# A change to a kernel

A Trainium2 kernel in Tile. Each change is traced through the code before it is run; then its result is given, and at the end why.

## The inputs

From the reference program:

~~~python
D_MODEL = 1024
BATCH = 1
SEQ = 1024
DEPTH = 1
GLA_HEADS = 4
GLA_DK = D_MODEL // 2 // GLA_HEADS
GLA_DV = D_MODEL // GLA_HEADS
GLA_RANK = 16
GLA_GATE_NORM = 16.0
GDN_HEADS = 8
GDN_DK = D_MODEL // GDN_HEADS
GDN_DV = D_MODEL // GDN_HEADS
CONV_K = 4
CHUNK = 64
D_FF = 4 * D_MODEL
EPS = 1e-6
GLA_QK = GLA_HEADS * GLA_DK
GLA_V = GLA_HEADS * GLA_DV
GDN_QK = GDN_HEADS * GDN_DK
GDN_V = GDN_HEADS * GDN_DV
GDN_CONV_DIM = 2 * GDN_QK + GDN_V
IN_WIDTHS = (GLA_QK, GLA_QK, GLA_V, GLA_V, GLA_RANK,
             GDN_CONV_DIM, GDN_V, GDN_HEADS, GDN_HEADS,
             D_MODEL, D_MODEL)
IN_DIM = 2 * GLA_QK + 2 * GLA_V + GLA_RANK + GDN_CONV_DIM + GDN_V + 2 * GDN_HEADS + 2 * D_MODEL
kernel_name = 'hybrid_gla_gdn_gated_merge_block'
_drawn_inputs = setup_inputs
def setup_inputs(seed: int = 0) -> dict:
    key = jax.random.key(seed)
    ks = jax.random.split(key, 24)
    L, D = DEPTH, D_MODEL
    f32 = jnp.float32
    def nrm(k, shape, scale):
        return jax.random.normal(k, shape, f32) * scale
    def gain(k, n):
        return 1.0 + 0.02 * jax.random.normal(k, (L, n), f32)
    dt = jnp.exp(jax.random.uniform(ks[13], (L, GDN_HEADS), f32, np.log(1e-3), np.log(1e-1)))
    return {
        'x': jax.random.normal(ks[0], (BATCH, SEQ, D), f32),
        'c': jax.random.normal(ks[1], (BATCH, D), f32),
        'ada_w': nrm(ks[2], (L, D, 6 * D), D ** -0.5),
        'ada_b': nrm(ks[3], (L, 6 * D), 0.02),
        'pre_mix_w': gain(ks[4], D),
        'post_mix_w': gain(ks[5], D),
        'pre_mlp_w': gain(ks[6], D),
        'post_mlp_w': gain(ks[7], D),
        'w_in': nrm(ks[8], (L, D, IN_DIM), D ** -0.5),
        'gla_w_lr': nrm(ks[9], (L, GLA_RANK, GLA_QK), GLA_RANK ** -0.5),
        'gla_b_lr': nrm(ks[10], (L, GLA_QK), 0.1),
        'gla_onorm_w': gain(ks[11], GLA_DV),
        'gdn_conv_w': nrm(ks[12], (L, CONV_K, GDN_CONV_DIM), CONV_K ** -0.5),
        'gdn_a_log': jnp.log(jax.random.uniform(ks[14], (L, GDN_HEADS), f32, 1.0, 16.0)),
        'gdn_dt_bias': dt + jnp.log(-jnp.expm1(-dt)),
        'gdn_onorm_w': gain(ks[15], GDN_DV),
        'w_branch_gla': nrm(ks[16], (L, GLA_V, D), GLA_V ** -0.5),
        'w_branch_gdn': nrm(ks[17], (L, GDN_V, D), GDN_V ** -0.5),
        'w_out': nrm(ks[18], (L, D, D), D ** -0.5),
        'mlp_w1': nrm(ks[19], (L, D, D_FF), D ** -0.5),
        'mlp_w2': nrm(ks[20], (L, D_FF, D), D_FF ** -0.5),
    }
def setup_inputs(seed=0):
    import zlib
    import numpy as np
    out = dict(_drawn_inputs(seed))
    spreads = {}
    factors = {'pre_mix_w': 3.241,
     'post_mix_w': 4.996,
     'pre_mlp_w': 19.06,
     'post_mlp_w': 24.034,
     'gla_onorm_w': 31.208,
     'gdn_onorm_w': 32.409,
     'gla_b_lr': 3.012}
    for name, (base, spread) in spreads.items():
        noise = np.random.default_rng([zlib.crc32(name.encode()), seed]).standard_normal(out[name].shape)
        drawn = base * np.exp(spread * noise) if base else spread * noise
        out[name] = __import__('jax').numpy.asarray(drawn.astype(out[name].dtype))
    for name, factor in factors.items():
        out[name] = (out[name] * factor).astype(out[name].dtype)
    return out
~~~

## The kernel

This version passes the check below. Parts that the changes do not touch are left out, as marked.

~~~python
from contextlib import ExitStack, nullcontext
import concourse.bass as bass
import concourse.tile as tile
from concourse import mybir
from concourse.masks import make_identity
from concourse._compat import with_exitstack
F32 = mybir.dt.float32
F32R = mybir.dt.float32r
I32 = mybir.dt.int32
U32 = mybir.dt.uint32
AF = mybir.ActivationFunctionType
ALU = mybir.AluOpType
PSUM = bass.MemoryType.PSUM
DRAM = bass.MemoryType.DRAM
D = 1024
S = 1024
NT = 8
EPS = 1e-6
C_AQ, C_AK, C_AV, C_AG, C_LR = 0, 512, 1024, 2048, 3072
C_DQ, C_DK, C_DV, C_DG, C_BETA, C_DA, C_MA, C_MD = 3088, 4112, 5136, 6160, 7184, 7192, 7200, 8224
N4, NWT, NHD, NSL = 30, 8, 4, 2
class InOrder:
    def __init__(self, tc, engine):
        self.tc, self.engine, self.strict, self.last = tc, engine, False, None
    def __getattr__(self, name):
        fn = getattr(self.engine, name)
        if not self.strict:
            return fn
        def call(*args, **kw):
            with self.tc.issue_after(self.last) if self.last else nullcontext():
                r = fn(*args, **kw)
            self.last = r.ins
            return r
        return call
@with_exitstack
def block_kernel(ctx: ExitStack, tc: tile.TileContext, x, c, ada_w, ada_b, pre_mix_w, post_mix_w,
# ... lines 37 to 42 left out
    cp = ctx.enter_context(tc.tile_pool(name="cp", bufs=1))
    sm = ctx.enter_context(tc.tile_pool(name="sm", bufs=3))
    w4 = ctx.enter_context(tc.tile_pool(name="w4", bufs=1))
    rp = ctx.enter_context(tc.tile_pool(name="rp", bufs=2))
    pm = ctx.enter_context(tc.tile_pool(name="pm", bufs=2, space=PSUM))
    pa = ctx.enter_context(tc.tile_pool(name="pa", bufs=4, space=PSUM))
    dr = ctx.enter_context(tc.tile_pool(name="dr", bufs=1, space=DRAM))
    V, A, G, T = engines = [InOrder(tc, e) for e in (nc.vector, nc.scalar, nc.gpsimd, nc.tensor)]
    DMA, ST = nc.sync, nc.scalar
    uid, last = [0], {}
    def nm(p):
        uid[0] += 1
        return f"{p}{uid[0]}"
    tag_bufs = {"w4": N4, "wt": NWT, "hd": NHD, "sl": NSL}
    def t4(shape=(128, 1024), dt=F32, p="t", tag="w4"):
        return w4.tile(list(shape), dt, tag=tag, name=nm(p), bufs=tag_bufs[tag])
    def pmt():
        return pm.tile([128, 1024], F32, tag="pm", name=nm("pm"))
    def pat(shape=(128, 512)):
        return pa.tile(list(shape), F32, tag="pa", name=nm("pa"))
    def dump(name, src, dst=None):
        if dbg and name in dbg:
            DMA.dma_start(dbg[name] if dst is None else dst(dbg[name]), src)
    def rsqrt(v, n):
        if n == 64:
            r, t = t4((128, n), p="rs"), t4((128, n), p="rt")
        else:
            r, t = small(n, "rs"), small(n, "rt")
        V.tensor_scalar(t.bitcast(I32), v.bitcast(I32), 1, None, ALU.logical_shift_right)
        V.tensor_scalar(r.bitcast(I32), t.bitcast(I32), -1.0, float(0x5F3759DF), ALU.mult, ALU.add)
        V.tensor_scalar(v, v, -0.5, None, ALU.mult)
        for _ in range(3):
            if n == 1:
                V.scalar_tensor_tensor(t, r, r, v, ALU.mult, ALU.mult)
            else:
                V.tensor_mul(t, r, r)
                V.tensor_mul(t, t, v)
            last["rs"] = V.scalar_tensor_tensor(r, t, 1.5, r, ALU.add, ALU.mult).ins
        return r
    def small(n, p="s", bufs=3, dt=F32):
        return sm.tile([128, n], dt, tag=f"{p}{n}", name=nm(p), bufs=bufs)
    def silu_half(y):
        t = t4(p="si")
        A.activation(t, y, AF.Tanh)
        V.scalar_tensor_tensor(y, t, 1.0, y, ALU.add, ALU.mult)
        return y
    def silu_twice(ps):
        t = t4(p="si")
        A.activation(t, ps, AF.Tanh, scale=0.5)
        for h_ in (slice(0, 512), slice(512, 1024)):
            last["ev"] = V.scalar_tensor_tensor(t[:, h_], t[:, h_], 1.0, ps[:, h_], ALU.add, ALU.mult).ins
        return t
    def sigmoid(dst, src, eng):
        A.activation(dst, src, AF.Tanh, scale=0.5)
        eng.tensor_scalar(dst, dst, 0.5, 0.5, ALU.mult, ALU.add)
# ... lines 98 to 112 left out
        for dst, src in smalls[2 * i:2 * i + 2]:
            with tc.issue_after(last["ld"]):
                last["ld"] = DMA.dma_start(dst, src).ins
    ident = cp.tile([128, 128], F32, name="ident")
    make_identity(nc, ident)
    onesR = cp.tile([128, 128], F32R, name="onesR")
# ... lines 119 to 122 left out
    raw_lba = rp.tile([128, 8, 32], F32, tag="raw", name=nm("raw"))
    vcol = cp.tile([128, 79], F32, name="vcol")
    ccol = cp.tile([128, 96], F32, name="ccol")
    def ada_acc(acc, off, col0, n=256):
        raw = rp.tile([128, 8, n], F32, tag="raw", name=nm("araw"))
        DMA.dma_start(raw, ada_w[:, col0:col0 + n].rearrange("(k p) c -> p k c", p=128))
        a = acc[:, off:off + n]
        V.tensor_scalar(a, raw[:, 0, :], sc[:, 0:1], None, ALU.mult)
        for k in range(1, 8):
            V.scalar_tensor_tensor(a, raw[:, k, :], sc[:, k:k + 1], a, ALU.mult, ALU.add)
    sh1 = cp.tile([128, 8], F32, name="sh1")
    am1 = cp.tile([128, 8], F32, name="am1")
    sh2 = cp.tile([128, 8], F32, name="sh2")
    am2 = cp.tile([128, 8], F32, name="am2")
    bm1 = cp.tile([128, 8], F32, name="bm1")
    def load_w(w, c0, n=256):
        raw = rp.tile([128, 8, n], F32, tag="raw", name=nm("raw"))
        last["dma"] = DMA.dma_start(raw, w[:, c0:c0 + n].rearrange("(k p) c -> p k c", p=128)).ins
        return raw
    for e in engines:
        e.strict = True
    ssq = cp.tile([128, 8], F32, name="ssq")
    sc = cp.tile([128, 8], F32, name="sc")
    sct = cp.tile([128, 8], F32, name="sct")
    def x_norm(g):
        for i in (2 * g, 2 * g + 1):
            A.activation(t4(p="jk"), xs[i], AF.Square, accum_out=ssq[:, i:i + 1])
        v = small(2, "xv")
        V.tensor_scalar(v, ssq[:, 2 * g:2 * g + 2], 1.0 / D, EPS, ALU.mult, ALU.add)
        r = rsqrt(v, 2)
        for i in range(2):
            (V if i and g == 3 else G).tensor_scalar(xs[2 * g + i], xs[2 * g + i], r[:, i:i + 1], 1.0, ALU.mult, ALU.mult)
    x_norm(0)
    ps = pat()
    T.transpose(ps[:, :79], vt, ident[:79, :79])
    T.transpose(ps[:, 128:224], cvt, ident[:96, :96])
    V.tensor_copy(vcol, ps[:, :79])
    V.tensor_scalar(ccol, ps[:, 128:224], 0.5, None, ALU.mult)
# ... lines 161 to 170 left out
    def ada_load(p):
        for kp in range(4):
            r_ = araw[(p, kp)] = t4((128, 2, 2, 256), p="araw", tag=("hd" if p == 0 else ("sl", "wt")[kp // 2] if p == 1 else "w4"))
            for s_ in range(2):
                with tc.issue_after(last["ld"]):
                    last["ld"] = DMA.dma_start(
                        r_[:, :, s_, :], ada_w[kp * 256:(kp + 1) * 256, s_ * 1024 + p * 256:s_ * 1024 + (p + 1) * 256]
                        .rearrange("(k p) c -> p k c", p=128)).ins
# ... lines 179 to 185 left out
    KPE = (0, 2, 2, 1)
    WARM = 14
    accs, pcol = {}, {}
    def ada_pe(p):
        pcol[p] = [pat()[:, 0:1] for _ in range(4)]
        for k in range(KPE[p]):
            for i, o_ in enumerate(pcol[p]):
                T.matmul(o_, araw[(p, k // 2)][:, k % 2, i // 2, (i % 2) * 128:(i % 2 + 1) * 128], sc[:, k:k + 1],
                         start=(k == 0), stop=False)
# ... lines 195 to 211 left out
    xT = [t4(p="xT") for _ in range(8)]
    banks = [pat() for _ in range(4)]
    for _ in range(2):
        ps = pmt()
        banks += [ps[:, 0:512], ps[:, 512:1024]]
    for i in range(4):
        for d in range(8):
            T.transpose(banks[d][:, i * 128:(i + 1) * 128], xs[i][:, d * 128:(d + 1) * 128], ident)
    for d in range(8):
        A.copy(xT[d][:, :512], banks[d])
    ada_part(0)
    for d0 in (0, 4):
        banks = [pat() for _ in range(4)]
        for i in range(4):
            for d in range(4):
                T.transpose(banks[d][:, i * 128:(i + 1) * 128], xs[4 + i][:, (d0 + d) * 128:(d0 + d + 1) * 128], ident)
        for d in range(4):
            if d0 and d % 2:
                V.tensor_copy(xT[d0 + d][:, 512:], banks[d])
            else:
                A.copy(xT[d0 + d][:, 512:], banks[d])
    ada_load(2)
    ada_load(3)
    hH, hL, hs = [None] * 8, [None] * 8, [None] * 8
    def ada_fin(p):
        if p == 0:
            ps = pat()
            pcol[p] = [ps[:, i:i + 1] for i in range(4)]
        for i, o_ in enumerate(pcol[p]):
            T.matmul(o_, accs[p][:, i // 2, (i % 2) * 128:(i % 2 + 1) * 128], ones[:, 0:1], start=(KPE[p] == 0), stop=True)
        for i, o_ in enumerate(pcol[p]):
            d = slice(2 * p + i % 2, 2 * p + i % 2 + 1)
            if i < 2:
                V.tensor_tensor(sh1[:, d], o_, adab[:, d], ALU.add)
            else:
                V.scalar_tensor_tensor(am1[:, d], o_, premix[:, d], bm1[:, d], ALU.mult, ALU.add)
    def modulate(p):
        def h(E, dst, d):
            if E is A:
                A.activation(dst, xT[d], AF.Identity, scale=am1[:, d:d + 1], bias=sh1[:, d:d + 1])
            else:
                E.tensor_scalar(dst, xT[d], am1[:, d:d + 1], sh1[:, d:d + 1], ALU.mult, ALU.add)
        d0, d1 = 2 * p, 2 * p + 1
        for d in (d0, d1):
            hH[d], hL[d], hs[d] = t4(dt=F32R, p="hH"), t4(dt=F32R, p="hL"), t4(p="h")
            h(A, hH[d], d)
        for d in (d1, d0) if p < 3 else (d0, d1):
# ... lines 259 to 262 left out
    def rhs_full(H, L):
        def get(k, hf, lo):
            t = L[k] if lo else H[k]
            return t[:, hf * 512:(hf + 1) * 512]
        return get
    h_rhs = rhs_full(hH, hL)
    clock = [0]
    agenda = []
    def at(dt, fn):
        agenda.append((clock[0] + dt, len(agenda) + uid[0] * 100000, fn))
        agenda.sort(key=lambda e: e[:2])
        uid[0] += 1
    def run_due():
        while agenda and agenda[0][0] <= clock[0]:
            fn = agenda.pop(0)[2]
            with tc.issue_after(last["pe"]):
                fn()
    def tick():
        clock[0] += 1
        run_due()
    def flush():
        while agenda:
            tick()
    def conv_w_tile(raw_ap, shape, tag="wt", E=G):
        wH = t4(shape, F32R, "wH", tag)
        wL = t4(shape, F32R, "wL", tag)
        A.copy(wH, raw_ap)
        E.tensor_tensor(wL, raw_ap, wH.bitcast(F32), ALU.subtract)
        return wH, wL
    def load_raw(w, c0, n=256):
        return raws0.pop(c0, None) or load_w(w, c0, n)
    def mm3(ps_ap, wh, wl, xh, xl, first, end):
        T.matmul(ps_ap, wh, xh, start=first, stop=False)
        T.matmul(ps_ap, wh, xl, start=False, stop=False)
        last["pe"] = T.matmul(ps_ap, wl, xh, start=False, stop=end).ins
    def dense_k(ps, wH, wL, rhs, k):
        for (wt, lo) in ((wH, 0), (wH, 1), (wL, 0)):
            for hf in range(2):
                last["pe"] = T.matmul(ps[:, hf * 512:(hf + 1) * 512], wt[:, k, :], rhs(k, hf, lo),
                                      start=(k == 0 and wt is wH and lo == 0), stop=(k == 7 and wt is wL)).ins
# ... lines 303 to 309 left out
    def splits():
        for w, c0, n, kt in plan:
            raw = load_raw(w, c0, n)
            if kt == 4:
                yield [conv_w_tile(raw[:, 4 * i:4 * i + 4, :], (128, 4, 256)) for i in range(2)]
            else:
                for i in range(n // 128):
                    yield conv_w_tile(raw[:, :, i * 128:(i + 1) * 128], (128, 8, 128))
        yield None
    ahead = [splits(), None]
    def next_w():
        cur = ahead[1] or next(ahead[0])
        ahead[1] = next(ahead[0])
        return cur
    def dense_b(rhs):
        wH, wL = next_w()
        ps = pmt()
        for k in range(8):
            dense_k(ps, wH, wL, rhs, k)
            tick()
        return ps
    def dense_n(n, rhs):
        for _ in range(n):
            yield dense_b(rhs)
    def first_tiles():
        wS = t4((128, 8, 64), F32R, "wS", "wt")
        A.copy(wS[:, :, 0:32], raw_lba)
        G.tensor_tensor(wS[:, :, 32:64], raw_lba, wS[:, :, 0:32].bitcast(F32), ALU.subtract)
        raw = load_raw(w_in, C_DK)
        wH, wL = [t4((128, 8, 128), F32R, "w0", "wt") for _ in range(2)]
        A.copy(wH, raw)
        pl, pk = pmt(), pmt()
        def mm(k, lo, parts="lk"):
            for part in parts:
                for hf in range(2):
                    hs_ = slice(hf * 512, (hf + 1) * 512)
                    st, sp, r_ = k == 0 and lo == 0, k == 7 and lo == 1, h_rhs(k, hf, lo)
                    if part == "l":
                        T.matmul(pl[:64, hs_], wS[:, k, :], r_, start=st, stop=sp)
                        continue
                    last["pe"] = T.matmul(pk[:, hs_], wH[:, k, :], r_, start=st, stop=False).ins
                    if lo:
                        last["pe"] = T.matmul(pk[:, hs_], wL[:, k, :], h_rhs(k, hf, 0), start=False, stop=sp).ins
        ada_fin(0)
        warm = pat()
        for _ in range(WARM):
            T.transpose(warm[:, :128], ident, ident)
        ada_pe(1)
        ada_part(1)
# ... lines 359 to 384 left out
        sb2 = t4((64, 1024), p="lb2")
        A.copy(sb2, pl[0:64, :])
        V.tensor_copy(sb[0:32], sb2[32:64])
        V.tensor_add(sb[0:32], sb[0:32], sb2[0:32])
# ... lines 389 to 391 left out
    ba_d = dr.tile([2, 8, 1024], F32, name="ba_d")
    gc_d = dr.tile([8, 1024], F32, name="gc_d")
    be_d = dr.tile([8, 1024], F32, name="be_d")
    dec_d = dr.tile([64], F32, name="dec_d")
    betaC = cp.tile([128, 64], F32, name="betaC")
    rbC = cp.tile([128, 64], F32, name="rbC")
    nbrC = cp.tile([128, 64], F32, name="nbrC")
    gcC = cp.tile([128, 64], F32, name="gcC")
    ksC = cp.tile([128, 64], F32, name="ksC")
    beC = cp.tile([128, 64], F32, name="beC")
    decB = cp.tile([128, 64], F32, name="decB")
    def gates_small(sb):
        ST.dma_start(ba_d[0], sb[16:24, :])
        ST.dma_start(ba_d[1], sb[24:32, :])
        with tc.issue_after(last["ev"]):
            V.tensor_copy(lrS[0:32], sb[0:32])
# ... lines 408 to 415 left out
        def sb64(p):
            used[0] += 1
            return tmp64[:, used[0] - 1, :]
        bt, at = sb64("bt"), sb64("at")
        DMA.dma_start(bt, ba_d[0].rearrange("h (t q) -> (h t) q", q=128))
        DMA.dma_start(at, ba_d[1].rearrange("h (t q) -> (h t) q", q=128))
        al = cp.tile([64, 1], F32, name="al")
        dtb = cp.tile([64, 1], F32, name="dtb")
# ... lines 424 to 433 left out
        A.activation(e, e, AF.Exp, scale=-1.0)
# ... lines 435 to 449 left out
        dec = cp.tile([64, 1], F32, name="dec")
        A.activation(dec, gc[:, 127:128], AF.Exp)
        with nc.allow_non_contiguous_dma(reason="tiny"):
            ST.dma_start(dec_d.rearrange("(r u) -> r u", u=1), dec)
        ST.dma_start(gc_d.rearrange("h (t q) -> (h t) q", q=128), gc)
        DMA.dma_start(decB, dec_d.partition_broadcast(128))
        ps = pat()
        for i, src in enumerate((beta, gc, kse)):
            T.transpose(ps[:, i * 64:(i + 1) * 64], src, ident[:64, :64])
        V.tensor_copy(betaC, ps[:, 0:64])
        V.tensor_copy(gcC, ps[:, 64:128])
        V.tensor_copy(ksC, ps[:, 128:192])
        A.activation(beC, gcC, AF.Exp)
        dump("beta", beta)
        dump("gc", gc)
        yield
    kT_d = [dr.tile([128, 1024], F32, name=f"kT_d{h}") for h in range(8)]
    kt_d = [dr.tile([128, 1024], F32, name=f"kt_d{h}") for h in range(8)]
    a21_d = [dr.tile([64, 8, 64], F32, name=f"a21_d{h}") for h in range(8)]
    X_d = dr.tile([128, 64, 64], F32, name="X_d")
    U_d = dr.tile([128, 64, 64], F32, name="U_d")
    def conv(ps, ct):
        y = t4(p="cv")
        A.activation(y, ps, AF.Copy, scale=ccol[:, 3 * 24 + ct:3 * 24 + ct + 1])
        for s in (1, 2, 3):
            last["ev"] = V.scalar_tensor_tensor(y[:, s:], ps[:, :S - s], ccol[:, (3 - s) * 24 + ct:(3 - s) * 24 + ct + 1],
                                                y[:, s:], ALU.mult, ALU.add).ins
        return y
    def r3(t, n=8):
        return t.rearrange("p (t q) -> p t q", t=n)
    def colb(col, n, q=128):
        return col.unsqueeze(2).to_broadcast([col.shape[0], n, q])
    ssK = cp.tile([128, 64], F32, name="ssK")
    quad = cp.tile([128, 4, 32], F32, name="quad")
    for a in range(0, 128, 32):
        V.tensor_copy(quad[a:a + 32], ident[a:a + 32, a:a + 32].unsqueeze(1).to_broadcast([32, 4, 32]))
    QT = 18
    def token_sums(sq, dst, dt, add=0.0):
        z = {}
        def part(hf):
            if not hf:
                z["t"], z["r"] = t4(p="sqt"), small(32, "sqr", 2)
            h_ = slice(hf * 512, (hf + 1) * 512)
            V.transpose(z["t"][:, h_], sq[:, h_])
            V.reduce_sum(z["r"][:, hf * 16:(hf + 1) * 16], r3(z["t"][:, h_], 16), axis=mybir.AxisListType.X)
        def total():
            ps = pat()
            T.matmul(ps[:, 0:32], quad.rearrange("p a b -> p (a b)"), z["r"], start=True, stop=True)
            for c in range(4):
                V.tensor_scalar(dst[32 * c:32 * c + 32], ps[32 * c:32 * c + 32, 0:32].rearrange("p (t c) -> p c t", c=4)[:, c],
                                add, None, ALU.add)
        at(dt, lambda: part(0))
        at(dt + 1, lambda: part(1))
        at(dt + 6, total)
    def gdn_k(h, ps, dt):
        k = silu_half(conv(ps, 8 + h))
        ktok = t4(p="ktok")
        def tr(hf):
            pt = pat()
            for i in range(4):
                T.transpose(pt[:, i * 128:(i + 1) * 128], k[:, (hf * 4 + i) * 128:(hf * 4 + i + 1) * 128], ident)
            for i in range(4):
                j = hf * 4 + i
                A.activation(ktok[:, j * 128:(j + 1) * 128], pt[:, i * 128:(i + 1) * 128], AF.Square,
                             accum_out=ssK[:, h * 8 + j:h * 8 + j + 1])
            A.copy(ktok[:, hf * 512:(hf + 1) * 512], pt)
            if hf:
                ST.dma_start(kt_d[h], ktok)
        at(5, lambda: ST.dma_start(kT_d[h], k))
        at(dt, lambda: tr(0))
        at(dt + 1, lambda: tr(1))
        at(dt + 14, lambda: gdn_A(h, k, 1))
    def decay(gr, h):
        with tc.issue_after(last["ev"]):
            for t in range(NT):
                V.scalar_tensor_tensor(gr[:, t * 128:(t + 1) * 128], gr[:, t * 128:(t + 1) * 128],
                                       gcC[:, h * 8 + t:h * 8 + t + 1], negmask, ALU.subtract, ALU.add)
        A.activation(gr, gr, AF.Exp)
    def gdn_D(h):
        gr = Dk[h] = t4(p="gr", tag="hd")
        DMA.dma_start(gr, gc_d[h].partition_broadcast(128))
        at(4, lambda: decay(gr, h))
    Dk = {}
    def gdn_A(h, kT, dt):
        dt_ = Dk.pop(h)
        a0 = t4(p="a0")
        def gram(hf):
            pt = pat()
            for i in range(4):
                kk = kT[:, (hf * 4 + i) * 128:(hf * 4 + i + 1) * 128]
                T.matmul(pt[:, i * 128:(i + 1) * 128], kk, kk, start=True, stop=True)
            V.tensor_mul(a0[:, hf * 512:(hf + 1) * 512], pt, dt_[:, hf * 512:(hf + 1) * 512])
            if hf:
                at(2, spill)
        def spill():
            a3 = r3(a0)
            xv = X_d[h * 16:(h + 1) * 16].rearrange("(t e) j i -> e j t i", e=2)
            ST.dma_start(xv[0], a3[0:64, :, 0:64])
            ST.dma_start(xv[1], a3[64:128, :, 64:128])
            ST.dma_start(a21_d[h], a3[0:64, :, 64:128])
        at(dt, lambda: gram(0))
        at(dt + 1, lambda: gram(1))
    def key_norms():
        V.tensor_scalar(ssK, ssK, EPS, None, ALU.add)
        r = rsqrt(ssK, 64)
        V.tensor_mul(rbC, r, betaC)
        V.tensor_mul(beC, beC, r)
        V.scalar_tensor_tensor(beC, beC, -1.0, rbC, ALU.mult, ALU.mult)
        V.scalar_tensor_tensor(nbrC, rbC, -1.0, r, ALU.mult, ALU.mult)
        ps = pat()
        T.transpose(ps[0:64, 0:128], nbrC, ident)
        nb = t4((128, 128), p="nbr")
        V.tensor_copy(nb[0:64], ps[0:64, 0:128])
        ST.dma_start(be_d.rearrange("h (t q) -> (h t) q", q=128), nb[0:64])
    def solve():
        RB = 16
        X = [t4((128, RB, 64), p="X") for _ in range(4)]
        nb = small(64, "nb", bufs=1)
        with tc.issue_after(last["dma"]):
            DMA.dma_start(nb, be_d.rearrange("h (u q) -> (h u) q", q=64))
        for b in range(4):
            with tc.issue_after(last["dma"]):
                DMA.dma_start(X[b], X_d[:, b * RB:(b + 1) * RB, :])
        yield
        for b in range(4):
            V.tensor_mul(X[b], X[b], nb.unsqueeze(1).to_broadcast([128, RB, 64]))
            G.affine_select(out=X[b], in_=X[b], compare_op=ALU.is_gt, fill=0.0, base=-b * RB,
                            pattern=[[-1, RB], [1, 64]], channel_multiplier=0)
        yield
        tmp = t4((128, 1024), p="Xt")
        for j in range(1, 63):
            n = 63 - j
            row = X[j // RB][:, j % RB, j + 1:]
            ops, off = [], 0
            for b in sorted(range(4), key=lambda b: (b != (j + 1) // RB, b)):
                m = min((b + 1) * RB, j) - b * RB
                if m <= 0:
                    continue
                tv = tmp[:, off:off + m * n].rearrange("p (a b) -> p a b", a=m)
                off += m * n
                V.tensor_mul(tv, row.unsqueeze(1).to_broadcast([128, m, n]),
                             X[b][:, 0:m, j:j + 1].to_broadcast([128, m, n]))
                ops.append((X[b][:, 0:m, j + 1:], tv))
            for xv, tv in ops:
                V.tensor_add(xv, xv, tv)
            yield
        for b in range(4):
            G.affine_select(out=X[b], in_=X[b], compare_op=ALU.not_equal, fill=1.0, base=-b * RB,
                            pattern=[[-1, RB], [1, 64]], channel_multiplier=0)
            at(3, lambda b=b: ST.dma_start(U_d[:, b * RB:(b + 1) * RB, :], X[b]))
        yield
    Ub = []
    oa_d = [dr.tile([128, 1024], F32, name=f"oa_d{i}") for i in range(8)]
    od_d = [dr.tile([128, 1024], F32, name=f"od_d{i}") for i in range(8)]
    def gdn_head(h):
        U = Ub[h % 2]
# ... lines 606 to 608 left out
        a21 = sm.tile([64, 8, 64], F32, tag="a21", name=nm("a21"), bufs=1)
# ... lines 610 to 615 left out
        def u1():
            t11 = z["t11"] = t4((64, 8, 64), p="t11")
            lo, hi = slice(0, 32), slice(32, 64)
            for a_ in (lo, hi):
                for b_ in (lo, hi):
                    V.transpose(t11[b_, :, a_], U[a_, :, b_])
        def u2():
            py = pat()
            for t in range(NT):
                T.matmul(py[64:128, t * 64:(t + 1) * 64], a21[:, t, :], z["t11"][:, t, :], start=True, stop=True)
            z["yn"] = t4((128, 8, 64), p="yn")
            V.tensor_tensor(z["yn"][64:128], py[64:128, :].rearrange("p (t q) -> p t q", t=8),
                            colb(nbrC[64:128, h * 8:h * 8 + 8], 8, 64), ALU.mult)
        def u3():
            pu = pat()
            for t in range(NT):
                T.matmul(pu[0:64, t * 64:(t + 1) * 64], z["yn"][64:128, t, :], U[64:128, t, 64:128], start=True, stop=True)
            A.copy(U[0:64, :, 64:128], pu[0:64, :].rearrange("p (t q) -> p t q", t=8))
        at(5, u1)
        at(7, u2)
        at(9, u3)
        psq = dense_b(h_rhs)
        q = silu_half(conv(psq, h))
        vq = small(8, "vq")
        qj = t4(p="qj")
        attT = t4(p="attT")
        def att(hf):
            pt = pat()
            for i in range(4):
                sl = slice((hf * 4 + i) * 128, (hf * 4 + i + 1) * 128)
                T.matmul(pt[:, i * 128:(i + 1) * 128], kT[:, sl], q[:, sl], start=True, stop=True)
            V.tensor_mul(attT[:, hf * 512:(hf + 1) * 512], pt, Dt[:, hf * 512:(hf + 1) * 512])
        at(6, lambda: att(0))
        at(7, lambda: att(1))
        at(8, lambda: A.activation(qj, q, AF.Square))
        token_sums(qj, vq, QT, EPS)
        psv = dense_b(h_rhs)
        ktok, eg = t4(p="kt", tag="hd"), t4(p="eg")
        DMA.dma_start(ktok, kt_d[h])
        DMA.dma_start(eg, gc_d[h].partition_broadcast(128))
        A.activation(eg, eg, AF.Exp)
        vv = silu_half(conv(psv, 16 + h))
        bv = t4(p="bv")
        G.tensor_tensor(eg, q, eg, ALU.mult)
        qd = eg
        G.tensor_tensor(r3(ktok), r3(ktok), colb(ksC[:, h * 8:h * 8 + 8], 8), ALU.mult)
        ks = ktok
        def vt_(hf):
            pt = pat()
            for i in range(4):
                t = hf * 4 + i
                T.transpose(pt[:, i * 128:(i + 1) * 128], vv[:, t * 128:(t + 1) * 128], ident)
            V.tensor_tensor(r3(bv)[:, hf * 4:hf * 4 + 4, :], r3(pt, 4),
                            colb(rbC[:, h * 8 + hf * 4:h * 8 + hf * 4 + 4], 4), ALU.mult)
        at(6, lambda: vt_(0))
        at(7, lambda: vt_(1))
        if h == 7:
            for i in range(4):
                at(i + 1, oa_s.more)
        psg = dense_b(h_rhs)
        sg = silu_twice(psg)
        ob = t4(p="ob")
        so = small(8, "so")
        rqs = small(8, "rqs")
        c = {"st": None}
        def c0(t):
            sl = slice(t * 128, (t + 1) * 128)
            pk = pat()
            T.matmul(pk[:, :128], kT[:, sl], c["st"], start=True, stop=True)
            V.scalar_tensor_tensor(bv[:, sl], pk[:, :128], beC[:, h * 8 + t:h * 8 + t + 1], bv[:, sl], ALU.mult, ALU.add)
        def c1(t):
            pv = pat()
            T.matmul(pv[:, :128], U[:, t, :], bv[:, t * 128:(t + 1) * 128], start=True, stop=True)
            vn = c["vn"] = sm.tile([128, 128], F32, tag="vn", name=nm("vn"), bufs=3)
            V.tensor_copy(vn, pv[:, :128])
        def c2(t):
            sl = slice(t * 128, (t + 1) * 128)
            i, hf, st, vn = t % 4, t // 4, c["st"], c["vn"]
            if t < NT - 1:
                pS = pat()
                T.matmul(pS[:, :128], ks[:, sl], vn, start=True, stop=True)
                sn = c["st"] = sm.tile([128, 128], F32, tag="st", name=nm("st"), bufs=3)
                if t:
                    V.scalar_tensor_tensor(sn, st, decB[:, h * 8 + t:h * 8 + t + 1], pS[:, :128], ALU.mult, ALU.add)
                else:
                    V.tensor_copy(sn, pS[:, :128])
            if i == 0:
                c["po"] = pat()
            po = c["po"]
            T.matmul(po[:, i * 128:(i + 1) * 128], attT[:, sl], vn, start=True, stop=(t == 0))
            if t:
                T.matmul(po[:, i * 128:(i + 1) * 128], qd[:, sl], st, start=False, stop=True)
            if i == 3:
                for i in range(4):
                    t_ = hf * 4 + i
                    A.activation(ob[:, t_ * 128:(t_ + 1) * 128], po[:, i * 128:(i + 1) * 128], AF.Square,
                                 accum_out=so[:, t_:t_ + 1])
                A.copy(ob[:, hf * 512:(hf + 1) * 512], po)
            if t == NT - 1:
                rq = rsqrt(vq, 8)
                V.tensor_scalar(rqs, rq, 128.0 ** -0.5, None, ALU.mult)
                rr = small(8, "rr")
                V.tensor_mul(rr, rqs, rqs)
                V.tensor_mul(rr, rr, so)
                V.tensor_scalar(rr, rr, 1.0 / 128, EPS, ALU.mult, ALU.add)
                ro = rsqrt(rr, 8)
                rf = small(8, "rf")
                V.tensor_mul(rf, ro, rqs)
                G.tensor_tensor(r3(ob), r3(ob), colb(rf, 8), ALU.mult)
        def fin(hf):
            pt = pat()
            for i in range(4):
                t = hf * 4 + i
                T.transpose(pt[:, i * 128:(i + 1) * 128], ob[:, t * 128:(t + 1) * 128], ident)
            V.scalar_tensor_tensor(sg[:, hf * 512:(hf + 1) * 512], pt, don, sg[:, hf * 512:(hf + 1) * 512], ALU.mult, ALU.mult)
            if hf:
                at(2, lambda: ST.dma_start(od_d[h], sg))
                dump("odT", sg, lambda t: t[h * 128:(h + 1) * 128, :])
        for t in range(NT):
# ... lines 735 to 743 left out
    def gla_gate(hh):
        b, m = t4(p="b"), t4(p="zm")
        def lr(hf):
            pz, hs_ = pat(), slice(hf * 512, (hf + 1) * 512)
            T.matmul(pz, wlrS[:, hh * 128:(hh + 1) * 128], lrS[:, hs_], start=True, stop=True)
            A.activation(b[:, hs_], pz, AF.Abs, bias=blr[:, hh:hh + 1])
            V.tensor_scalar(m[:, hs_], pz, blr[:, hh:hh + 1], 0.0, ALU.add, ALU.min)
        def decays():
            A.activation(b, b, AF.Exp, scale=-1.0)
            A.activation(b, b, AF.Ln, bias=1.0)
            G.tensor_tensor(m, m, b, ALU.subtract)
            V.tensor_tensor_scan(b, smask[0], m, 0.0, ALU.mult, ALU.add)
            A.activation(m, b, AF.Exp, scale=1.0 / 16)
            A.activation(b, b, AF.Exp, scale=-1.0 / 16)
            dec = small(16, "gdec")
            V.tensor_copy(dec, m.rearrange("p (t q) -> p t q", q=64)[:, :, 63])
            gates[hh] = m, b, dec
# ... lines 761 to 763 left out
    def gla_head(hh):
# ... lines 765 to 774 left out
        at_, d2 = gatt[0], dec.rearrange("p (t e) -> p t e", e=2)
        d12 = small(8, "d12")
        V.tensor_mul(d12, d2[:, :, 0], d2[:, :, 1])
        qH, qL = t4(dt=F32R, p="qd"), t4(dt=F32R, p="qd")
        kst, kstL = t4(dt=F32R, p="kst"), t4(dt=F32R, p="kst")
        atH, atL = t4((128, 8, 128), F32R, p="at"), t4((128, 8, 128), F32R, p="at")
        def scores(hf):
            pt = pat()
            for i in range(4):
                t = hf * 4 + i
                c0, c1 = slice(t * 128, t * 128 + 64), slice(t * 128 + 64, t * 128 + 128)
                T.matmul(pt[0:64, i * 128:i * 128 + 64], ki[:, c0], qd[:, c0], start=True, stop=True)
                T.matmul(pt[0:64, i * 128 + 64:i * 128 + 128], ks[:, c0], qd[:, c1], start=True, stop=True)
                T.matmul(pt[64:128, i * 128 + 64:i * 128 + 128], ki[:, c1], qd[:, c1], start=True, stop=True)
            p3 = r3(pt, 4)
            V.copy_predicated(at_[0:64, hf * 4:hf * 4 + 4, :], cmask[0:64, :].unsqueeze(1).to_broadcast([64, 4, 128]), p3[0:64])
            V.copy_predicated(at_[64:128, hf * 4:hf * 4 + 4, 64:128],
                              cmask[64:128, 64:128].unsqueeze(1).to_broadcast([64, 4, 64]), p3[64:128, :, 64:128])
            a_ = slice(hf * 4, hf * 4 + 4)
            A.copy(atH[:, a_], at_[:, a_])
            V.tensor_tensor(atL[:, a_], at_[:, a_], atH[:, a_].bitcast(F32), ALU.subtract)
            if hf:
# ... lines 797 to 799 left out
                G.tensor_tensor(qd4[:, :, 1, :], qd4[:, :, 1, :], colb(d2[:, :, 0], 8, 64), ALU.mult)
                A.copy(qH, qd)
                V.tensor_tensor(qL, qd, qH.bitcast(F32), ALU.subtract)
        def ktr(hf):
            pt = pat()
            for i in range(4):
                t = hf * 4 + i
                T.transpose(pt[:, i * 128:(i + 1) * 128], ks[:, t * 128:(t + 1) * 128], ident)
            k_ = slice(hf * 512, (hf + 1) * 512)
            A.copy(kst[:, k_], pt)
            V.tensor_tensor(kstL[:, k_], pt, kst[:, k_].bitcast(F32), ALU.subtract)
        at(6, lambda: scores(0))
# ... lines 812 to 816 left out
        for g in range(2):
            ps = pmt()
            vtile, vlow = t4((128, 4, 256), F32R, p="v"), t4((128, 4, 256), F32R, p="v", tag="hd")
            for i in range(4):
                tok = slice((g * 4 + i) * 128, (g * 4 + i + 1) * 128)
                pp = ps[:, i * 256:(i + 1) * 256]
                for k in range(8):
# ... lines 824 to 827 left out
                    if k % 4 == 3:
                        tick()
            A.copy(vtile, r3(ps, 4))
            V.tensor_tensor(vlow, r3(ps, 4), vtile.bitcast(F32), ALU.subtract)
            vts.append((vtile, vlow))
        ob = [t4((128, 4, 256), p="go") for _ in range(2)]
        so = small(8, "gso")
        sts = t4((128, 2, 2, 256), F32R, p="sts")
        c = {"st": None}
        def state(t):
            st, sl = c["st"], slice(t * 128, (t + 1) * 128)
            vh, vl = [v_[:, t % 4, :] for v_ in vts[t // 4]]
            pS = pat()
            mm3(pS[:, :256], kst[:, sl], kstL[:, sl], vh, vl, True, True)
            sn = c["st"] = sm.tile([128, 256], F32, tag="gst", name=nm("gst"), bufs=3)
            if t:
                V.scalar_tensor_tensor(sn, st, d12[:, t:t + 1], pS[:, :256], ALU.mult, ALU.add)
            else:
                V.tensor_copy(sn, pS[:, :256])
            A.copy(sts[:, t % 2, 0], sn)
            V.tensor_tensor(sts[:, t % 2, 1], sn, sts[:, t % 2, 0].bitcast(F32), ALU.subtract)
        def step(t):
            sl = slice(t * 128, (t + 1) * 128)
            vh, vl = [v_[:, t % 4, :] for v_ in vts[t // 4]]
            e = t % 2
            if e == 0:
                c["po"] = pat()
            po = c["po"]
            mm3(po[:, e * 256:(e + 1) * 256], atH[:, t, :], atL[:, t, :], vh, vl, True, t == 0)
            if t:
                sp = sts[:, (t - 1) % 2]
                mm3(po[:, e * 256:(e + 1) * 256], qH[:, sl], qL[:, sl], sp[:, 0], sp[:, 1], False, True)
            if t < NT - 2:
                state(t + 1)
            if e:
                for t_ in (t - 1, t):
                    A.activation(ob[t // 4][:, t_ % 4, :], po[:, (t_ % 2) * 256:(t_ % 2 + 1) * 256], AF.Square,
                                 accum_out=so[:, t_:t_ + 1])
                A.copy(ob[t // 4][:, t % 4 - 1:t % 4 + 1, :], po.rearrange("p (t q) -> p t q", t=2))
            if t == NT - 1:
                V.tensor_scalar(so, so, 1.0 / 256, EPS, ALU.mult, ALU.add)
                r = rsqrt(so, 8)
                for g in range(2):
# ... lines 871 to 879 left out
        def fin(ft, g):
            pt = pat()
            for i in range(4):
                T.transpose(pt[:, i * 128:(i + 1) * 128], ob[g][:, i, ft * 128:(ft + 1) * 128], ident)
            s_ = sg[ft][:, g * 512:(g + 1) * 512]
            V.scalar_tensor_tensor(s_, pt, gon[:, ft:ft + 1], s_, ALU.mult, ALU.mult)
            if g:
                at(2, lambda: ST.dma_start(oa_d[hh * 2 + ft], sg[ft]))
                dump("oaT", sg[ft], lambda t: t[(hh * 2 + ft) * 128:(hh * 2 + ft + 1) * 128, :])
        for i in range(4):
            at(4 + i, lambda i=i: fin(i // 2, i % 2))
    sig_d = [[dr.tile([128, 1024], F32, name=f"sg_d{i}_{j}") for j in range(8)] for i in range(2)]
    def branch_gate(i):
        for j, ps in enumerate(dense_n(8, h_rhs)):
            s_ = t4(p="sig")
            sigmoid(s_, ps, G)
            at(4, lambda s_=s_, j=j: ST.dma_start(sig_d[i][j], s_))
            yield
    sb_lba, pk0 = first_tiles()
    cmask = cp.tile([128, 128], U32, name="cmask")
    negmask = cp.tile([128, 128], F32, name="negmask")
    with tc.issue_after(G.last):
        causal = t4((128, 128), p="causal")
        G.memset(causal, 1.0)
        G.affine_select(out=causal, in_=causal, compare_op=ALU.is_ge, fill=0.0, base=0,
                        pattern=[[1, 128]], channel_multiplier=-1)
        G.tensor_copy(cmask, causal)
        G.memset(negmask, 0.0)
        G.affine_select(out=negmask, in_=negmask, compare_op=ALU.is_ge, fill=-1e30, base=0,
                        pattern=[[1, 128]], channel_multiplier=-1)
    gs = gates_small(sb_lba)
    def key_tiles():
        with tc.issue_after(G.last), tc.issue_after(A.last):
            ahead[1] = next(ahead[0])
        yield pk0
        yield from dense_n(7, h_rhs)
    for h, ps in enumerate(key_tiles()):
        gdn_k(h, ps, 7)
        if h == 0:
            next(gs)
        elif h == 1:
            next(gs)
        if h:
            gdn_D(h - 1)
    gdn_D(7)
    sv = solve()
    at(10, key_norms)
    at(26, lambda: next(sv))
    for j in range(64):
        at(34 + j * 30 // 16, lambda: next(sv, None))
    smask[0] = t4(p="smask")
    G.memset(smask[0], 1.0)
    G.memset(smask[0].rearrange("p (t q) -> p t q", q=64)[:, :, 0:1], 0.0)
    for i in range(2):
        for j, _ in enumerate(branch_gate(i)):
            if (i, j) == (1, 6):
                gla_gate(0)
    def col_sums(acc, use):
        H, L = [t4(dt=F32R, p="aS", tag="hd") for _ in range(2)]
        A.copy(H, acc)
        G.tensor_tensor(L, acc, H.bitcast(F32), ALU.subtract)
        def half(hf):
            ps, hs_ = pat(), slice(hf * 512, (hf + 1) * 512)
            T.matmul(ps, onesR, H[:, hs_], start=True, stop=False)
            T.matmul(ps, onesR, L[:, hs_], start=False, stop=True)
            use(ps, hf)
        at(5, lambda: half(0))
        at(6, lambda: half(1))
    def gate_row(acc, j0, wvec, dst):
        gw = t4(p="gw", tag="sl")
        br = t4(p="br", tag="sl")
        DMA.dma_start(gw, ada_b[0][j0 * 128:j0 * 128 + 1024].partition_broadcast(128))
        DMA.dma_start(br, wvec[0].partition_broadcast(128))
        def use(ps, hf):
            V.tensor_tensor(gw[:, hf * 512:(hf + 1) * 512], ps, gw[:, hf * 512:(hf + 1) * 512], ALU.add)
            if hf:
                V.tensor_tensor(gw, gw, br, ALU.mult)
                at(2, lambda: ST.dma_start(dst, gw))
        col_sums(acc, use)
    def ada_cols(acc, dst, j0, then=None):
        tm = t4((128, 4, 128), p="tm", tag="sl")
        def use(ps, hf):
            V.tensor_tensor(tm, r3(ps, 4), ident.unsqueeze(1).to_broadcast([128, 4, 128]), ALU.mult)
            V.reduce_sum(dst[:, 4 * hf:4 * hf + 4], tm, axis=mybir.AxisListType.X)
            if hf:
                V.tensor_tensor(dst, dst, adab[:, j0:j0 + 8], ALU.add)
                if then:
                    then()
        col_sums(acc, use)
    gw_d = [dr.tile([128, 1024], F32, name=f"gw_d{i}") for i in range(2)]
# ... lines 970 to 986 left out
    gatt.append(t4((128, 8, 128), p="gatt"))
# ... lines 988 to 992 left out
    class Split:
        def __init__(self, srcs):
            self.srcs, self.H, self.L = srcs, [], []
        def more(self):
            k = len(self.H)
            f = t4(p="os", tag="hd")
            DMA.dma_start(f, self.srcs[k])
            self.H.append(t4(dt=F32R, p="oH"))
            self.L.append(t4(dt=F32R, p="oL"))
            V.tensor_copy(self.H[k], f)
            (G if k % 2 else V).tensor_tensor(self.L[k], f, self.H[k].bitcast(F32), ALU.subtract)
        def rest(self):
            while len(self.H) < 8:
                self.more()
            return rhs_full(self.H, self.L)
# ... lines 1008 to 1014 left out
    def load_sig(i, j):
        s_ = t4(p="sl", tag="sl")
        DMA.dma_start(s_, sig_d[i][j])
        return s_
    za = []
    for j, ps in enumerate(dense_n(8, oa_s.rest())):
# ... lines 1021 to 1029 left out
    for j, ps in enumerate(dense_n(8, od_s.rest())):
# ... lines 1031 to 1034 left out
        for kp, hf in {1: ((0, 0), (0, 1)), 3: ((1, 0), (1, 1)), 5: ((2, 0),), 7: ((3, 0), (2, 1), (3, 1))}.get(j, ()):
            H = mH[kp][hf] = t4((128, 2, 512), F32R, "mH")
            L = mL[kp][hf] = t4((128, 2, 512), F32R, "mL")
# ... lines 1038 to 1042 left out
    for k2 in range(4):
        raw = rp.tile([128, 2, 1024], F32, tag="raw", name=nm("raw"))
# ... lines 1045 to 1049 left out
    x1_d = [dr.tile([128, 1024], F32, name=f"x1_d{i}") for i in range(8)]
# ... lines 1051 to 1053 left out
    for t in range(NT):
        hf, to = t // 4, (t % 4) * 128
        ps = pmt()
        for k in range(8):
            H, L = mH[k // 2][hf][:, k % 2, to:to + 128], mL[k // 2][hf][:, k % 2, to:to + 128]
# ... lines 1059 to 1065 left out
        jk = t4(p="jk")
        v = small(1, "cv")
        A.activation(jk, ps, AF.Square, accum_out=v)
        V.tensor_scalar(v, v, 1.0 / D, EPS, ALU.mult, ALU.add)
        r = rsqrt(v, 1)
        V.scalar_tensor_tensor(jk, ps, r, gw1, ALU.mult, ALU.mult)
        V.tensor_add(xr, xr, jk)
        at(5, lambda xr=xr, t=t: ST.dma_start(x1_d[t], xr))
        dump("x1", xr, lambda z: z[t * 128:(t + 1) * 128, :])
        v = small(1, "cv")
        A.activation(jk, xr, AF.Square, accum_out=v)
        V.tensor_scalar(v, v, 1.0 / D, EPS, ALU.mult, ALU.add)
        r = rsqrt(v, 1)
        V.tensor_scalar(jk, xr, r, None, ALU.mult)
        h2 = t4((128, 8, 128), p="h2")
        h2s.append(h2)
        def tr(g, jk=jk, h2=h2):
            pt = pat()
            for i in range(4):
                T.transpose(pt[:, i * 128:(i + 1) * 128], jk[:, (g * 4 + i) * 128:(g * 4 + i + 1) * 128], ident)
            for i in range(4):
                k = g * 4 + i
                A.activation(h2[:, k, :], pt[:, i * 128:(i + 1) * 128], AF.Identity, scale=am2[:, k:k + 1], bias=sh2[:, k:k + 1])
        def split(hf=hf):
            for kp in range(4):
                H = gH[kp][hf] = t4((128, 2, 512), F32R, "gH")
                L = gL[kp][hf] = t4((128, 2, 512), F32R, "gL")
                for i in range(4):
                    src = h2s[hf * 4 + i][:, 2 * kp:2 * kp + 2, :]
                    h_, l_ = H[:, :, i * 128:(i + 1) * 128], L[:, :, i * 128:(i + 1) * 128]
                    V.tensor_copy(h_, src)
                    V.tensor_tensor(l_, src, h_.bitcast(F32), ALU.subtract)
        at(9, lambda tr=tr: tr(0))
        at(10, lambda tr=tr: tr(1))
        if t % 4 == 3:
            at(11, split)
    NG = 16
    w1t, yt = {}, {}
    def load_w1(g):
        raw = load_raw(mlp_w1, g * 256)
        w1t[g] = [conv_w_tile(raw[:, :, i * 128:(i + 1) * 128], (128, 8, 128)) for i in range(2)]
    def mlp1(g, hf):
        ps = pmt()
# ... lines 1109 to 1116 left out
        A.activation(r, ps, AF.Relu)
        A.activation(r, r, AF.Square)
        H, L = t4((128, 2, 512), F32R, "yH"), t4((128, 2, 512), F32R, "yL")
        r_ = r.rearrange("p (t q) -> p t q", t=2)
# ... lines 1121 to 1123 left out
    def load_w2(g):
        raw = rp.tile([128, 2, 1024], F32, tag="raw", name=nm("raw"))
        DMA.dma_start(raw, mlp_w2[g * 256:(g + 1) * 256, :].rearrange("(k p) c -> p k c", p=128))
        return [conv_w_tile(raw[:, i, :], (128, 1024)) for i in range(2)]
    yacc, post = [None] * NT, []
    gw2 = [None]
    def mlp2(g, w2, toks):
        for t in toks:
            hf, to = t // 4, (t % 4) * 128
            halves = t == NT - 1 and g[-1] == NG - 1
            ps = [pat(), pat()] if halves else pmt()
            for cfs in ((0,), (1,)) if halves else ((0, 1),):
                for g_ in g:
                    H, L = yt[(g_, hf)]
# ... lines 1138 to 1152 left out
    def finish(t, ps):
        ya, xr, jk, yg, end = yacc[t], t4(p="xr"), t4(p="jk"), t4(p="yg"), t == NT - 1
        DMA.dma_start(xr, x1_d[t])
        parts = [slice(0, 512), slice(512, 1024)] if end else [slice(0, 1024)]
        v2 = small(2, "fv")
        for i, c_ in enumerate(parts):
            add = V.tensor_tensor(ya[:, c_], ps[i] if end else ps, ya[:, c_], ALU.add).ins
            sq = A.activation(jk[:, c_], ya[:, c_], AF.Square, accum_out=v2[:, i:i + 1]).ins
        for i, c_ in enumerate(parts):
            ins = (V if end and not i else G).tensor_tensor(yg[:, c_], ya[:, c_], gw2[0][:, c_], ALU.mult).ins
        while post:
            post.pop()(add, sq, ins)
        v = small(1, "cv")
        if end:
            V.tensor_add(v, v2[:, 0:1], v2[:, 1:2])
        V.tensor_scalar(v, v if end else v2[:, 0:1], 1.0 / D, EPS, ALU.mult, ALU.add)
        r = rsqrt(v, 1)
        def scale(add, sq, ins):
            if t == NT - 2:
                with tc.issue_after(add):
                    V.scalar_tensor_tensor(xr, yg, r, xr, ALU.mult, ALU.add)
            else:
                with tc.issue_after(sq):
                    A.activation(yg, yg, AF.Copy, scale=r)
                with tc.issue_after(ins):
                    G.tensor_tensor(xr, xr, yg, ALU.add)
            DMA.dma_start(out[t * 128:(t + 1) * 128, :], xr)
        if not end:
            post.append(scale)
        else:
            for i, c_ in enumerate(parts):
                V.scalar_tensor_tensor(xr[:, c_], yg[:, c_], r, xr[:, c_], ALU.mult, ALU.add)
                (ST if i else DMA).dma_start(out[t * 128:(t + 1) * 128, c_], xr[:, c_])
    load_w1(0)
    load_w1(1)
# ... lines 1188 to 1209 left out
_INS = ['x', 'c', 'ada_w', 'ada_b', 'pre_mix_w', 'post_mix_w', 'pre_mlp_w', 'post_mlp_w', 'w_in', 'gla_w_lr',
        'gla_b_lr', 'gla_onorm_w', 'gdn_conv_w', 'gdn_a_log', 'gdn_dt_bias', 'gdn_onorm_w', 'w_branch_gla',
        'w_branch_gdn', 'w_out', 'mlp_w1', 'mlp_w2']
_OUTS = [((1, 1024, 1024), 'float32')]
def kernel(**inputs):
    import numpy as _np
    import concourse.bacc as _bacc
    import concourse.tile as _tile
    from concourse import mybir as _mybir
    from concourse.bass_utils import run_bass_kernel_spmd as _run
    nc = _bacc.Bacc("TRN2", target_bir_lowering=False, num_devices=1)
    arrays, args = {}, []
    for name in _INS:
        a = _np.ascontiguousarray(inputs[name])
        arrays[f"in_{name}_dram"] = a
        args.append(nc.dram_tensor(f"in_{name}_dram", a.shape, _mybir.dt.from_np(a.dtype), kind="ExternalInput").ap())
    for i, (shape, dtype) in enumerate(_OUTS):
        dt = _mybir.dt.from_np(_np.dtype(dtype))
        args.append(nc.dram_tensor(f"out_{i}_dram", shape, dt, kind="ExternalOutput").ap())
    with _tile.TileContext(nc) as tc:
# ... lines 1230 to 1233 left out
~~~

## The check

Each version is built for the chip and then run in the instruction-level simulator with its race detector on. The run must end, and the outputs must be finite and agree with the reference within bounds. A version can fail by a data race, a semaphore race, a deadlock, NaN or inf, wrong values, a read of memory that it has not written, or a refusal by the build. The simulator fills memory that was never written with NaN and refuses most reads of bytes that still belong to an earlier tile. Tile gives a tile its slot at its first write; tiles of one tag take their slots in the order in which the code first writes them, while other ready work may be reordered; a deadlock over slots is found when the kernel is built.

## Change 1, to the kernel above

~~~diff
--- before.py
+++ after.py
@@ -484,6 +484,12 @@
     for a in range(0, 128, 32):
         V.tensor_copy(quad[a:a + 32], ident[a:a + 32, a:a + 32].unsqueeze(1).to_broadcast([32, 4, 32]))
     QT = 18
+    def quad_sums(z, dst, add):
+        ps = pat()
+        T.matmul(ps[:, 0:32], quad.rearrange("p a b -> p (a b)"), z, start=True, stop=True)
+        for c in range(4):
+            V.tensor_scalar(dst[32 * c:32 * c + 32], ps[32 * c:32 * c + 32, 0:32].rearrange("p (t c) -> p c t", c=4)[:, c],
+                            add, None, ALU.add)
     def token_sums(sq, dst, dt, add=0.0):
         z = {}
         def part(hf):
@@ -492,32 +498,27 @@
             h_ = slice(hf * 512, (hf + 1) * 512)
             V.transpose(z["t"][:, h_], sq[:, h_])
             V.reduce_sum(z["r"][:, hf * 16:(hf + 1) * 16], r3(z["t"][:, h_], 16), axis=mybir.AxisListType.X)
-        def total():
-            ps = pat()
-            T.matmul(ps[:, 0:32], quad.rearrange("p a b -> p (a b)"), z["r"], start=True, stop=True)
-            for c in range(4):
-                V.tensor_scalar(dst[32 * c:32 * c + 32], ps[32 * c:32 * c + 32, 0:32].rearrange("p (t c) -> p c t", c=4)[:, c],
-                                add, None, ALU.add)
         at(dt, lambda: part(0))
         at(dt + 1, lambda: part(1))
-        at(dt + 6, total)
+        at(dt + 6, lambda: quad_sums(z["r"], dst, add))
     def gdn_k(h, ps, dt):
         k = silu_half(conv(ps, 8 + h))
-        ktok = t4(p="ktok")
+        kb = t4(p="kb")
         def tr(hf):
-            pt = pat()
-            for i in range(4):
-                T.transpose(pt[:, i * 128:(i + 1) * 128], k[:, (hf * 4 + i) * 128:(hf * 4 + i + 1) * 128], ident)
-            for i in range(4):
-                j = hf * 4 + i
-                A.activation(ktok[:, j * 128:(j + 1) * 128], pt[:, i * 128:(i + 1) * 128], AF.Square,
-                             accum_out=ssK[:, h * 8 + j:h * 8 + j + 1])
-            A.copy(ktok[:, hf * 512:(hf + 1) * 512], pt)
+            V.transpose(kb[:, hf * 512:(hf + 1) * 512], k[:, hf * 512:(hf + 1) * 512])
             if hf:
-                ST.dma_start(kt_d[h], ktok)
+                for a in range(4):
+                    ST.dma_start(kt_d[h].rearrange("(c p) (t a f) -> a p t c f", c=4, t=8, a=4)[a],
+                                 kb[32 * a:32 * a + 32].rearrange("p (t c f) -> p t c f", t=8, c=4))
+                A.activation(kb, kb, AF.Square)
+        def sums():
+            z = small(32, "sqr", 2)
+            V.reduce_sum(z, r3(kb, 32), axis=mybir.AxisListType.X)
+            at(2, lambda: quad_sums(z, ssK[:, h * 8:h * 8 + 8], EPS))
         at(5, lambda: ST.dma_start(kT_d[h], k))
         at(dt, lambda: tr(0))
         at(dt + 1, lambda: tr(1))
+        at(dt + 5, sums)
         at(dt + 14, lambda: gdn_A(h, k, 1))
     def decay(gr, h):
         with tc.issue_after(last["ev"]):
@@ -550,7 +551,6 @@
         at(dt, lambda: gram(0))
         at(dt + 1, lambda: gram(1))
     def key_norms():
-        V.tensor_scalar(ssK, ssK, EPS, None, ALU.add)
         r = rsqrt(ssK, 64)
         V.tensor_mul(rbC, r, betaC)
         V.tensor_mul(beC, beC, r)
@@ -687,7 +687,10 @@
             pv = pat()
             T.matmul(pv[:, :128], U[:, t, :], bv[:, t * 128:(t + 1) * 128], start=True, stop=True)
             vn = c["vn"] = sm.tile([128, 128], F32, tag="vn", name=nm("vn"), bufs=3)
-            V.tensor_copy(vn, pv[:, :128])
+            if t:
+                V.tensor_copy(vn, pv[:, :128])
+            else:
+                A.copy(vn, pv[:, :128])
         def c2(t):
             sl = slice(t * 128, (t + 1) * 128)
             i, hf, st, vn = t % 4, t // 4, c["st"], c["vn"]
@@ -698,7 +701,7 @@
                 if t:
                     V.scalar_tensor_tensor(sn, st, decB[:, h * 8 + t:h * 8 + t + 1], pS[:, :128], ALU.mult, ALU.add)
                 else:
-                    V.tensor_copy(sn, pS[:, :128])
+                    A.copy(sn, pS[:, :128])
             if i == 0:
                 c["po"] = pat()
             po = c["po"]
~~~

### Trace

1. The hunks in order.
 - A new helper `quad_sums(z, dst, add)` takes one `pa` bank, does a matmul of `quad` with `z` [128,32], then four VectorE evacuations of 32 partitions each into `dst`.
 - `token_sums` drops its inner `total` and calls `quad_sums` at dt+6.
 - `gdn_k` replaces `ktok`, its eight PE transposes, its eight `accum_out` writes to `ssK` and its one store. It now has `kb` (tag "w4"), two VectorE transposes, four stores to `kt_d[h]`, a Square in place, and a new callback `sums` at dt+5. That callback reduces into a "sqr32" tile and schedules `quad_sums` two ticks later into `ssK[:, h*8:h*8+8]`.
 - `key_norms` loses its EPS add.
 - `c1` and `c2` move the t = 0 copies from VectorE to ScalarE.

2. `quad_sums` in `token_sums`: same operands as the removed `total`. `z["r"]` is looked up when the callback runs at dt+6, after both parts at dt and dt+1. The 32 output columns are 128 bytes of a 2 KiB bank. The evacuation reads one PSUM input, into SBUF, with partition starts 0, 32, 64, 96 on both sides. This closes.

3. Does the block transpose put keys where the stores expect them? The Trainium skill states that the VectorE transpose works on independent 32×32 blocks. So `kb[32a+p, 32b+f] = k[32a+f, 32b+p]`, with b = 4t+c. Source view `"p (t c f) -> p t c f"` at (p,t,c,f) therefore holds channel 32a+f of token 128t+32c+p. The destination view `"(c p) (t a f) -> a p t c f"` at [a] addresses row 32c+p, column 128t+32a+f. That is token-within-tile by (t, channel), the layout of the old `ktok`. For a=3, p=31, t=7, c=3, f=31: source row 127, column 1023; destination row 127, column 1023. The indices agree.

4. Are the stores legal in shape? Each is [32,8,4,32] on both sides, and the SBUF side steps partitions only in dim 0. The DRAM side has steps 1024, 128, 32768, 1 with counts 32, 8, 4, 32, so runs are 128 bytes. That is 32·8·4 = 1024 runs a store, far below the 65,535 limit per engine. The DRAM side as written has four counted dims. The Trainium skill does not say how many dims a builder accepts for a plain DMA, so this remains an unresolved risk and cannot carry the verdict.

5. Does `A.activation(kb, kb, AF.Square)` overwrite data the stores still read? Both accesses are to a tile from a pool, and the dependency tracking orders the write after the four reads. The four stores cover disjoint columns of `kt_d[h]` and are ordered against the later `DMA.dma_start(ktok, kt_d[h])` in the same way. No race.

6. Are the sums right? `r3(kb, 32)` is [128,32,32], reduced over f, giving z[32a+p, 4t+c], the sum over block a's channels for one token. `quad` is the 32×32 identity replicated over four row blocks and four column blocks, so the matmul adds over a and repeats the result in each quadrant. The evacuation for quadrant c picks columns (t,c): `dst[32c+p, t]` = the sum for token 128t+32c+p. Adding EPS there matches the EPS add removed from `key_norms`. The arithmetic is right, provided it has happened by the time `ssK` is used.

7. When is `ssK` written? `gdn_k(h, ps, 7)` is called at some clock C. `tr(0)` falls at C+7 and `tr(1)` at C+8, `sums` at `dt + 5` = C+12, and its `at(2, ...)` puts `quad_sums` at C+14. For h = 0, C is the start of the loop, and C+14 arrives while later key tiles run at eight ticks each. For h = 3 likewise: C+14 lies within the second following tile. Those columns are in time.

8. And h = 7? Call its clock C7. After `gdn_k(7, ...)` come `gdn_D(6)`, exhaustion of `key_tiles()` (no tick, since `dense_n` simply ends), `gdn_D(7)`, `sv = solve()` (a generator, not yet started), and `at(10, key_norms)`. No `tick()` lies between, so `key_norms` is due at C7+10. The last key head's `sums` is due at C7+12 and its `quad_sums` at C7+14. `run_due` pops entries in clock order, so `key_norms` is emitted first. Previously the `accum_out` writes came at C7+7 and C7+8, both before 10.

9. Could something else fill `ssK[:, 56:64]`? The tile is `ssK = cp.tile([128, 64], ...)`. The printed code before the reader writes it only per head in `gdn_k`, and the removed `V.tensor_scalar(ssK, ssK, EPS, ...)` was not an initialisation. Could Tile reorder the later writer ahead? No: dependencies follow code order, so the writes traced at C7+14 become write-after-read behind `rsqrt`, never its source.

10. What does `key_norms` read? `rsqrt(ssK, 64)` starts with `V.tensor_scalar(t.bitcast(I32), v.bitcast(I32), 1, ...)` over all 64 columns; columns 56 to 63 have never been written on any partition. Next `V.tensor_scalar(v, v, -0.5, ...)` reads the same NaN fill, and it would spread through `rbC`, `beC` and `nbrC` for head 7. Head 6 has its write at C7−8+14 = C7+6, so its columns are ready.

11. The remaining places. "sqr32" with two slots: z lives two ticks per head and heads are eight ticks apart, so it does not run out there. `kb` is held to C+12 in place of C+8, a small lengthening in 30 slots. `A.copy(vn, pv[:, :128])` and `A.copy(sn, pS[:, :128])` are fp32 PSUM reads by ScalarE into SBUF, legal, with the same tiles and readers.

12. Weighed up: the read of `ssK[:, 56:64]` four ticks before its writer is certain on every schedule. NaN in later values is its consequence, and the four-dim stores are a lesser uncertainty at build. The forecast is a read of never-written memory in `key_norms`.

Verdict before the run: it reads memory that it has not written, or goes out of bounds (chance of passing: 4 in 100).

### Result

The version read memory that it had not written, or went out of bounds.

~~~text
RuntimeError: Attempt to read data for sbuf tensor ssK_431 (id: 88) accessed memory that's partially uninitialized
~~~

## Trying a fix

Steps 8 and 10 name the fault: the message's `ssK_431` is `ssK`, and `rsqrt(ssK, 64)` reads it from C7+10, whereas head 7's `quad_sums` is emitted at C7+14. The repair here places `key_norms` after that tick and before `next(sv)` at C7+26.

~~~diff
--- before.py
+++ after.py
@@ -927,5 +927,5 @@
     gdn_D(7)
     sv = solve()
-    at(10, key_norms)
+    at(15, key_norms)
     at(26, lambda: next(sv))
     for j in range(64):
~~~

At C7+15 every column of `ssK` has been written, EPS included, and the store to `be_d` is still emitted eleven ticks before `solve` loads it. The consumers of `rbC`, `beC` and `nbrC` come later still. The move changes the order of "w4" slots and "pa" banks around head 6's `gdn_A`, so a slot deadlock is possible, but `kb` is already done by then. Wrong values from the new stores are a small remaining risk. Chance of passing: 88 in 100.

The patched version passed the check.

The run confirms that a delay of 15 cures the fault: `key_norms` is now traced after the last `quad_sums`, and the values agree with the reference. The patched version was not run on a chip. The patch adds no explicit dependency: with the callbacks in this order, Tile itself orders the reads of `ssK` in `key_norms` after head 7's writes. It gives up five of the sixteen ticks between `key_norms` and the first `next(sv)`, and it keeps every part of the change. The printed lines show no second place to mend.

## Why change 1 failed

The rule comes from the code and the check: `run_due` emits callbacks in clock order, and a VectorE read, as here, of bytes without an earlier writer is refused. Before the change, head 7's `accum_out` writes came at ticks 7 and 8, ahead of `key_norms` at 10. A chip would be harmed (not run): the code computes head 7's `rbC`, `beC` and `nbrC` from whatever those SBUF bytes held.

The trace in hindsight. The forecast was right. Steps 8 and 10 decided it, and both hold: the run with `key_norms` traced later passes.

The doubt left open in step 4, the four-dim stores to `kt_d[h]`, is settled for the build and the simulator by the patched version, since the repair leaves those stores alone. The block-transpose indexing of steps 3 and 6 and the in-place Square of step 5 also stand in that version, though no run tested them alone. Neither result shows how these run on a chip.

To carry over. When a change moves a producer to a later scheduled callback, or nests another `at` inside one, add up the total delay for each loop trip, the last one above all, and compare the tick it gives with the tick of every consumer that reads any of those bytes.
